# A change to a kernel

A Trainium2 kernel in raw Bass for eight cores. Each change is traced through the code before it is run; then its result is given, and at the end why.

## The inputs

From the reference program:

~~~python
D_MODEL = 2048
BATCH = 1
SEQ = 512
DEPTH = 1
D_MIX = D_MODEL
D_ATTN = D_MIX // 2
D_CONV = D_MIX - D_ATTN
ATTN_HEAD_DIM = 64
ATTN_VALUE_DIM = 2 * ATTN_HEAD_DIM
N_ATTN_HEADS = D_ATTN // ATTN_VALUE_DIM
QK_COLS = N_ATTN_HEADS * 2 * ATTN_HEAD_DIM
V_COLS = N_ATTN_HEADS * ATTN_VALUE_DIM
GLU_COLS = 2 * D_CONV
D_IN_PROJ = 2 * QK_COLS + V_COLS + GLU_COLS
CONV_WIDTH = 31
QUERY_BLOCK = 128
REL_BUCKETS = 32
REL_MAX_EXACT = REL_BUCKETS // 2
REL_MAX_DISTANCE = 128
PEER_HEADS = 8
PEER_N_KEYS = 128
PEER_N_EXPERTS = PEER_N_KEYS * PEER_N_KEYS
PEER_KEY_DIM = 256
PEER_HALF_DIM = PEER_KEY_DIM // 2
PEER_TOPK = 16
PEER_TOKEN_BLOCK = 128
LN_EPS = 1e-5
DEEPNORM_ALPHA = (2.0 * DEPTH) ** 0.25
DEEPNORM_BETA = (8.0 * DEPTH) ** -0.25
kernel_name = "hybrid_diffattn_conformer_peer_deepnorm"
_drawn_inputs = setup_inputs
def setup_inputs(seed: int = 0) -> dict:
    key = jax.random.key(seed)
    ks = jax.random.split(key, 24)
    f32 = jnp.float32
    nrm = lambda k, shape: jax.random.normal(k, shape, f32)
    L = DEPTH
    return {
        "x": nrm(ks[0], (BATCH, SEQ, D_MODEL)),
        "w_in": nrm(ks[1], (L, D_MODEL, D_IN_PROJ)) * D_MODEL ** -0.5,
        "b_glu": 0.02 * nrm(ks[2], (L, GLU_COLS)),
        "conv_w": nrm(ks[3], (L, CONV_WIDTH, D_CONV)) * CONV_WIDTH ** -0.5,
        "conv_b": 0.02 * nrm(ks[4], (L, D_CONV)),
        "conv_ln_g": 1.0 + 0.02 * nrm(ks[5], (L, D_CONV)),
        "conv_ln_b": 0.02 * nrm(ks[6], (L, D_CONV)),
        "lambda_q1": 0.1 * nrm(ks[7], (L, ATTN_HEAD_DIM)),
        "lambda_k1": 0.1 * nrm(ks[8], (L, ATTN_HEAD_DIM)),
        "lambda_q2": 0.1 * nrm(ks[9], (L, ATTN_HEAD_DIM)),
        "lambda_k2": 0.1 * nrm(ks[10], (L, ATTN_HEAD_DIM)),
        "subln_g": 1.0 + 0.02 * nrm(ks[11], (L, ATTN_VALUE_DIM)),
        "rel_bias": 0.1 * nrm(ks[12], (REL_BUCKETS, N_ATTN_HEADS)),
        "w_out": nrm(ks[13], (L, D_MIX, D_MODEL)) * (D_MIX ** -0.5) * DEEPNORM_BETA,
        "ln1_g": 1.0 + 0.02 * nrm(ks[14], (L, D_MODEL)),
        "ln1_b": 0.02 * nrm(ks[15], (L, D_MODEL)),
        "peer_wq": nrm(ks[16], (L, D_MODEL, PEER_HEADS * PEER_KEY_DIM)) * D_MODEL ** -0.5,
        "peer_keys": nrm(ks[17], (L, PEER_HEADS, 2, PEER_N_KEYS, PEER_HALF_DIM)) * PEER_HALF_DIM ** -0.5,
        "peer_u": nrm(ks[18], (L, PEER_N_EXPERTS, D_MODEL)) * D_MODEL ** -0.5,
        "peer_v": nrm(ks[19], (L, PEER_N_EXPERTS, D_MODEL)) * DEEPNORM_BETA,
        "ln2_g": 1.0 + 0.02 * nrm(ks[20], (L, D_MODEL)),
        "ln2_b": 0.02 * nrm(ks[21], (L, D_MODEL)),
    }
def setup_inputs(seed=0):
    import zlib
    import numpy as np
    out = dict(_drawn_inputs(seed))
    spreads = {}
    factors = {'b_glu': 2.91,
     'conv_ln_g': 2.832,
     'conv_ln_b': 3.117,
     'lambda_q2': 3.453,
     'lambda_k2': 5.172,
     'ln2_g': 8.247,
     'ln2_b': 7.945,
     'lambda_q1': 3.561,
     'lambda_k1': 4.627,
     'subln_g': 2.932}
    for name, (base, spread) in spreads.items():
        noise = np.random.default_rng([zlib.crc32(name.encode()), seed]).standard_normal(out[name].shape)
        drawn = base * np.exp(spread * noise) if base else spread * noise
        out[name] = __import__('jax').numpy.asarray(drawn.astype(out[name].dtype))
    for name, factor in factors.items():
        out[name] = (out[name] * factor).astype(out[name].dtype)
    return out
~~~

## The kernel

This version passes the check below. Parts that the changes do not touch are left out, as marked.

~~~python
import math
from contextlib import ExitStack
import numpy as np
import concourse.bass as bass
from concourse import mybir
from concourse.alu_op_type import AluOpType as ALU
F32 = mybir.dt.float32
F32R = mybir.dt.float32r
U32 = mybir.dt.uint32
ACT = mybir.ActivationFunctionType
AX_X = mybir.AxisListType.X
CORES = 8
P = 128
T = 512
OWN = T // CORES
D = 2048
KT = D // P
CB = 512
HEADS = 8
DH = 64
DC = 1024
CT = DC // P
TAPS = 31
HALO = TAPS - 1
CONV_T = HALO + OWN
CH_PAR = TAPS + 5
# ... lines 27 to 32 left out
EPS = 1e-5
# ... lines 34 to 37 left out
QK_COLS = HEADS * 2 * DH
V_COL0 = 2 * QK_COLS
GLU_COL0 = V_COL0 + HEADS * 2 * DH
# ... lines 41 to 43 left out
LK, UK = 4, 2
RAW_SLOTS = 6
HI_SLOTS = 6
KEY_SLOTS = 4
SLOT_BYTES = LK * 512 * 4
# ... lines 49 to 60 stand in the diff
    return LOADS[u // 2], 2 * LOADS[:u // 2].count(LOADS[u // 2]) + u % 2
U_WQ = at("W", 0)
WIDE = [u for u in range(UNITS) if unit(u)[0] in "GKX"]
# ... lines 64 to 68 left out
GLU_T_BANKS = (6, 7)
Q_BANKS = (4, 5)
QT_BANKS = (6, 4)
# ... lines 72 to 78 stand in the diff
LN_BANK = 7
QP_BANKS = (0, 1)
SC_BANKS = (6, 7)
# ... lines 82 to 85 left out
LAST_REST = ("G", 20)
TAIL_AT = ("G", 0)
# ... lines 88 to 108 left out
def follow(kind, n):
    v = at(kind, n)
    w = wide_before(v) + HI_SLOTS
    return WIDE[w] if w < len(WIDE) else max(v, WIDE[-1])
FREE_AT = ([-1, -3, -1] + [-2] * (RAW_SLOTS - 3) + [at("K", 12 + n // 2) for n in range(KEY_SLOTS)]
           + [at("O", 0)] + [at("O", 3)] * 3 + [at("O", 7)] + [at("K", 14)] * LATE_KEY_SLOTS + [at("X", 7)] * 2)
# ... lines 115 to 120 left out
    before = [max((k for k in range(l) if slots[k] == slots[l]), default=None) for l in range(len(slots))]
# ... lines 122 to 133 left out
    def wait(self, behind=0):
        if self.total > behind:
            self.eng.wait_ge(self.sem, self.total - behind)
def layer(nc, first_rows, x_tailT, x_restT, x_loads, x_own, par, lam_rows, weights, rel_bias_t,
# ... lines 138 to 141 left out
    def place(name, shape, dt, at=None):
        size = (int(np.prod(shape[1:])) * 4 + 31) // 32 * 32
        if at is None:
            at = top[0]
# ... lines 146 to 163 left out
    mixT = place("mixT", [P, KT, OWN], F32, X_TAIL)[0]
# ... lines 165 to 174 left out
    pad_s = pars[:, CT * CH_PAR + HALO + 1:CT * CH_PAR + HALO + 1 + T]
    ident = fixed("ident", [P, P], F32)
    alpha_id = fixed("alpha_id", [OWN, P], F32)
# ... lines 178 to 188 left out
    ms = fixed("ms", [P, HEADS // 2], F32)
# ... lines 190 to 228 left out
    sq_junk, e_ = place("sq_junk", [P, HEADS // 2, P], F32, HI + UK * CB * 4)[0::2]
# ... lines 230 to 263 left out
    with ctx:
        psum = ctx.enter_context(nc.psum_tensor("psum", [P, 8, CB], F32))
# ... lines 266 to 276 left out
        unit_used = sem("unit_used")
# ... lines 278 to 283 left out
        kT_ok, kT_late = sem("kT_ok"), sem("kT_late")
# ... lines 285 to 290 left out
        mix_conv, mix_attn = sem("mix_conv"), sem("mix_attn")
# ... lines 292 to 295 left out
        ms_ok, ms_std, ms_rec, attn_ok, attn_t = (sem(n) for n in (
# ... lines 297 to 299 left out
        ln_in, ln_stat, ln_halves, ln_step = sem("ln_in"), sem("ln_stat"), sem("ln_halves"), sem("ln_step")
# ... lines 301 to 331 left out
        def _(sp):
# ... lines 333 to 336 left out
            def load(l):
                s = slot_of[l]
                if load_before[l] is not None:
                    sp.wait_ge(unit_used, 2 * load_before[l] + 2)
                elif homes[s] == MISC:
                    sp.wait_ge(cl_mul, 1)
                elif homes[s] == EX:
                    sp.wait_ge(p_ps, HEADS)
                elif s in STAGE_SLOTS:
                    sp.wait_ge(stage_lo, 2 + UK * STAGE_SLOTS.index(s))
                    sp.wait_ge(stage_own, STAGE_SLOTS.index(s) + 1)
                elif s >= RAW_SLOTS:
                    sp.wait_ge(unit_used, FREE_AT[s] + 1)
# ... lines 350 to 368 left out
        def _(pool):
# ... lines 370 to 378 left out
            for half in range(2):
                nc.gpsimd.affine_select(out=pair_sum[:, :], in_=pair_sum[:, :], compare_op=ALU.not_equal, fill=1.0,
                                        base=-half * OWN, pattern=[[-1, OWN]], channel_multiplier=1).then_inc(consts, 1)
                pool.wait_ge(consts, 6 + half)
            def mask_bias(h):
                pool.wait_ge(bias_in[h % 2], 16 * (h // 2 + 1))
                b = bias_t[0:OWN, h % 2, :]
                nc.gpsimd.tensor_tensor(bias_t[OWN:P, h % 2, :], b, pad_s[0:OWN, :], ALU.add).then_inc(bias_ok, 1)
                pool.wait_ge(bias_ok, 2 * h + 1)
                nc.gpsimd.tensor_tensor(b, b, pad_s[0:OWN, :], ALU.add).then_inc(bias_ok, 1)
            def pick_rows():
                pool.wait_ge(unit_used, at("X", 5) + 1)
                pool.wait_ge(consts, 7)
                nc.gpsimd.tensor_copy(row_pick[:, :, :], ident[0:GB_ROWS, 0:GB_ROWS].unsqueeze(2).broadcast_to([GB_ROWS, GB_ROWS, OWN])).then_inc(pick_ok, 1)
            def last_columns():
# ... lines 394 to 396 left out
                nc.gpsimd.tensor_tensor(y[:, cols], y[:, cols], gb2[:, 0, cols], ALU.mult).then_inc(y_zg, 1)
                pool.wait_ge(y_zg, 1)
                nc.gpsimd.tensor_tensor(y[:, cols], y[:, cols], gb2[:, 1, cols], ALU.add).then_inc(y_pool, 1)
            def gather(table, slots, arrived, j):
                s = j % len(slots)
                if j < len(slots):
                    pool.wait_ge(unit_used, 2 * max(l for l in range(UNITS // 2) if slot_of[l] == slots[s]) + 2)
# ... lines 404 to 442 left out
        def _(act):
            def stage_high(kts):
                for kt in kts:
                    nc.scalar.activation(actT[:, kt, 0, :], stage_x(kt), ACT.Copy).then_inc(stage_hi, 1)
            def high(u):
# ... lines 448 to 462 left out
                if n >= HI_SLOTS:
                    act.wait_ge(unit_used, WIDE[n - HI_SLOTS] + 1)
# ... lines 465 to 473 left out
            def keep_keys(n, heads):
                act.wait_ge(unit_used, at("K", n) + 1)
                for h in heads:
                    nc.scalar.activation(kT[:, h, :], psum[:, K_BANKS[h % 4], :], ACT.Copy).then_inc(kT_ok, 1)
            def keep_glu(i, part):
                act.wait_ge(unit_used, at("G", (2 * i + part + 1) * BLOCK_UNITS - 1) + 1)
                if i:
                    act.wait_ge(glu_t, part + 1)
                nc.scalar.activation(glu_raw[:, part, :], psum[0:CONV_T, GLU_BANKS[2 * i + part], :], ACT.Copy).then_inc(glu_out, 1)
            def gate_sigmoid(i):
# ... lines 484 to 487 left out
                for c in range(4):
                    nc.scalar.activation(glu_sg[:, c, :], psum[:, GLU_T_BANKS[i], c * CONV_T:(c + 1) * CONV_T], ACT.Sigmoid,
                                         bias=chan[:, 4 * i + c, TAPS + 4:TAPS + 5]).then_inc(gate_sig, 1)
            def keep_queries(b):
                act.wait_ge(unit_used, at("Q", b * BLOCK_UNITS + BLOCK_UNITS - 1) + 1)
                if b:
                    act.wait_ge(q_t, 1)
                nc.scalar.activation(qs[:, :], psum[:, Q_BANKS[b], :], ACT.Copy, scale=DH ** -0.5).then_inc(qs_ok, 1)
            def conv_mean():
                act.wait_ge(cl_sum, 1)
                nc.scalar.activation(conv_mu[:, :], psum[:, CONV_BANK, 0:OWN], ACT.Copy, scale=1.0 / DC).then_inc(cl_mu, 1)
            def conv_squares():
                act.wait_ge(cl_sub, 1)
                nc.scalar.activation(conv_sq[:, :, :], conv_y[:, :, :], ACT.Square).then_inc(cl_sq, 1)
            def conv_deviation():
                act.wait_ge(cl_sum, 2)
                nc.scalar.activation(conv_std[:, :], psum[:, CONV_BANK, 0:OWN], ACT.Sqrt, scale=1.0 / DC, bias=EPS).then_inc(cl_std, 1)
            def conv_swish():
                act.wait_ge(cl_mul, 1)
                for ct in range(CT):
                    nc.scalar.activation(mixT[:, CT + ct, :], conv_y[:, ct, :], ACT.Silu, scale=chan[:, ct, TAPS + 1:TAPS + 2],
                                         bias=chan[:, ct, TAPS + 2:TAPS + 3]).then_inc(mix_conv, 1)
# ... lines 510 to 514 left out
            def first_biases():
# ... lines 516 to 518 left out
            def exps(h):
                act.wait_ge(at_max, h + 1)
                nc.scalar.activation(ex[:, h % 2, :], ex[:, h % 2, :], ACT.Exp, bias=neg_max[:, h:h + 1],
                                     accum_out=esum[:, h:h + 1]).then_inc(at_exp, 1)
                if h + 2 < HEADS:
# ... lines 524 to 528 left out
            def keep_px(n):
                b, c = divmod(n, 4)
                if c < 3:
                    act.wait_ge(px_ps, 3 * b + c + 1)
                else:
                    act.wait_ge(unit_used, at("X", 2 * b + 1) + 1)
# ... lines 535 to 552 stand in the diff
                act.dma_start(x1[:, HALF:D], x_own).then_inc(own_in, 16)
            def load_norm_rows():
                act.wait_ge(unit_used, at("X", 5) + 1)
                act.dma_start(gb_rows_s[:, :], gb_rows).then_inc(gb_in, 16)
            def keep_last_norm():
                act.wait_ge(gb2_ps, 4)
                for part in range(2):
                    for b in range(2):
                        nc.scalar.activation(gb2[:, part, b * CB:(b + 1) * CB], psum[:, GB2_BANKS[part][b], :], ACT.Copy).then_inc(gb2_ok, 1)
            def load_sub_keys():
                act.wait_ge(unit_used, at("V", KT - 1) + 1)
                act.dma_start(keysT[:, :, :], keys_t).then_inc(keys_in, 16)
            def first_deviation():
                act.wait_ge(ln_square, 1)
                nc.scalar.activation(ln_rstd[:, :], ln_var[:, :], ACT.Sqrt, bias=EPS).then_inc(ln_std, 1)
            def last_norm():
                act.wait_ge(y_var, 1)
                nc.scalar.activation(y_own[2][:, :], y_own[1][:, :], ACT.Sqrt, bias=EPS).then_inc(y_std, 1)
                act.wait_ge(y_shift, 1)
                act.wait_ge(gelu_ok, SLOTS)
                cols = slice(LAST_CUTS[2], HALF)
                nc.scalar.activation(y[:, cols], psum[:, ACC[1], LAST_CUTS[2] - CB:HALF - CB], ACT.Identity,
                                     scale=y_own[2][:, :], bias=y_own[3][:, :]).then_inc(y_z, 1)
# ... lines 576 to 587 left out
            def keep_queries2(g):
                act.wait_ge(unit_used, U_WQ + (g + 1) * BLOCK_UNITS)
# ... lines 590 to 601 left out
            def then(kind, n, task, *args):
                after[at(kind, n)].append(lambda: task(*args))
            def when_used(kind, n, task, *args):
                after[follow(kind, n)].append(lambda: task(*args))
            then("G", 1, load_parameters)
# ... lines 607 to 614 stand in the diff
            then("K", 7, keep_glu, 1, 1)
            then("K", 7, keep_queries, 0)
            then("K", 7, keep_keys, 7, range(0, 4))
# ... lines 618 to 639 left out
            for n in range(KT):
                then("X", min(n // 4 * 2 + 3, 7), keep_px, n)
                if n == 7:
# ... lines 643 to 651 stand in the diff
            for g in range(3):
                then("W", (9, 21, 29)[g], keep_queries2, g)
            then("W", 10, x1_copy)
            then("W", 12, gate_exp, 0)
# ... lines 656 to 670 left out
            nc.scalar.activation(ms[:, 1:2], ms[:, 0:1], ACT.Sqrt)
# ... lines 672 to 674 left out
        def _(pe):
            def parts(u):
                return hi[:, wide_before(u) % HI_SLOTS, :, :], unit_low(u)
            def key_unit(u, r):
                w = parts(u)
                for kk in range(UK):
                    kt = r * UK + kk
                    if kt < STAGED:
                        pe.wait_ge(stage_lo, kt + 1)
# ... lines 684 to 688 left out
                    for c in range(4):
                        for n, (wi, ai) in enumerate(PRODUCTS):
                            last = nc.tensor.matmul(psum[:, K_BANKS[c], :], w[wi][:, kk, c * P:(c + 1) * P], actT[:, kt, ai, :],
                                                    start=(kt == 0 and n == 0), stop=(kt == KT - 1 and n == 2))
                last.then_inc(unit_used, 1)
            def key_pair_unit(u, pair, r):
                w = [p.rearrange("p j (h c) -> p (j h) c", h=2) for p in parts(u)]
                for kk in range(2 * UK):
                    kt = r * 2 * UK + kk
                    for c in range(2):
                        if kt == 0:
                            pe.wait_ge(kT_ok, 2 * pair + c + 1)
                        for n, (wi, ai) in enumerate(PRODUCTS):
                            last = nc.tensor.matmul(psum[:, K_BANKS[2 * pair + c], :], w[wi][:, kk, c * P:(c + 1) * P], actT[:, kt, ai, :],
                                                    start=(kt == 0 and n == 0), stop=(kt == KT - 1 and n == 2))
                last.then_inc(unit_used, 1)
            def glu_unit(u, b, r):
                w = parts(u)
                for kk in range(UK):
                    kt = r * UK + kk
                    if kt == STAGED:
                        pe.wait_ge(tail_lo, 1)
                    if b >= 2 and kt == 0:
                        pe.wait_ge(glu_out, b - 1)
                    for n, (wi, ai) in enumerate(PRODUCTS):
                        last = nc.tensor.matmul(psum[0:CONV_T, GLU_BANKS[b], :], actT[:, kt, ai, T - CONV_T:T], w[wi][:, kk, :],
                                                start=(kt == 0 and n == 0), stop=(kt == KT - 1 and n == 2))
                last.then_inc(unit_used, 1)
            def own_unit(u, kt0, bank, lhs, first, end):
# ... lines 718 to 722 left out
                last.then_inc(unit_used, 1)
            def query_unit(u, b, r):
# ... lines 725 to 729 left out
                own_unit(u, r * UK, Q_BANKS[b], lambda kt: x_tail[:, kt, TAIL - OWN:TAIL], r == 0, r == BLOCK_UNITS - 1)
            def map_unit(u, b, r):
                if r % 2 == 0:
                    return
                if b == 0:
                    pe.wait_ge(p_lo, HEADS)
                for c in range(4):
# ... lines 737 to 740 left out
                    for kk in range(LK):
                        v = u - 1 + kk // UK
                        wide = (hi[:, wide_before(v) % HI_SLOTS, kk % UK, c * P:(c + 1) * P], unit_low(v)[:, kk % UK, c * P:(c + 1) * P])
                        for m, (wi, ai) in enumerate(PRODUCTS):
                            last = nc.tensor.matmul(psum[:, bank, :], wide[wi], (pT_hi, pT_lo)[ai][:, kk, :],
                                                    start=(kk == 0 and m == 0), stop=(kk == LK - 1 and m == 2))
                            if c == 3 and m == 2 and kk % UK == UK - 1:
                                last.then_inc(unit_used, 1)
                    if c < 3:
                        last.then_inc(px_ps, 1)
# ... lines 751 to 760 stand in the diff
                    kt = r * UK + kk
                    if b == 0:
# ... lines 763 to 771 stand in the diff
                l = u * UK // LK
# ... lines 773 to 780 stand in the diff
                                            start=(part == 0 and r == 0), stop=(part == 1 and r == CT - 1))
                last.then_inc(unit_used, 1)
            def wq_unit(u, i, r):
                if i == 0:
                    pe.wait_ge(x1T_ok, r // 4 + 1)
                own_unit(u, query_tile(r), ACC[i], lambda kt: x1T[:, kt, :], r == 0, r == BLOCK_UNITS - 1)
            def glu_transposes(i, part):
                pe.wait_ge(glu_out, 2 * i + part + 1)
                if part:
                    pe.wait_ge(gate_sig, 4 * i + 4)
                for c in range(4):
                    last = nc.tensor.transpose(psum[:, GLU_T_BANKS[i], c * CONV_T:(c + 1) * CONV_T],
                                               glu_raw[:, part, c * P:(c + 1) * P], ident[0:CONV_T, 0:CONV_T])
# ... lines 794 to 804 left out
            def logits(h):
# ... lines 806 to 811 left out
                else:
                    pe.wait_ge(kT_late, h - 5)
                nc.tensor.matmul(psum[:, LOGIT_BANK, :], qblk[:, h, :], kT[:, h, :], start=True, stop=True).then_inc(logit_ok, 1)
            def turn_maps(h):
# ... lines 816 to 818 left out
                else:
                    pe.wait_ge(conv_in_ok, 2)
                for k in range(T // P):
# ... lines 822 to 830 stand in the diff
                for _ in range(n):
                    nc.tensor.matmul(psum[:, bank, 0:P], ones[:, :], ones[:, :], start=True, stop=True)
            def norm_rows(row, bank):
# ... lines 834 to 836 left out
            def first_norm_rows(part):
                pe.wait_ge(gb_in, 16)
                pe.wait_ge(pick_ok, 1)
                for b in range(2):
                    norm_rows(4 * part + 2 * b, GB1_BANKS[part][b]).then_inc(gb1_ok, 1)
            def last_norm_rows():
                for part in range(2):
                    for b in range(2):
                        norm_rows(8 + 4 * part + 2 * b, GB2_BANKS[part][b]).then_inc(gb2_ps, 1)
# ... lines 846 to 857 left out
            def scores(g):
# ... lines 859 to 866 left out
                for r in range(4):
                    half, sub = divmod(r, 2)
                    head = half * PH // 2 + g
                    last = nc.tensor.matmul(psum[half * OWN:(half + 1) * OWN, SC_BANKS[g % 2], (g // 2 * 2 + sub) * NK:(g // 2 * 2 + sub + 1) * NK],
                                            qpT[:, g % 2, r, :], keysT[:, 2 * head + sub, :], start=True, stop=True)
                last.then_inc(sc_ps, 1)
# ... lines 873 to 879 stand in the diff
            then("K", 7, turn_queries, 0)
            then("K", 8, logits, 0)
# ... lines 882 to 894 left out
            then("K", 15, turn_maps, 5)
            then("K", 15, logits, 6)
# ... lines 897 to 908 stand in the diff
            then("W", 28, scores, 2)
            pe.wait_ge(consts, 2)
            keep_clock(20, GLU_BANKS[0])
            pe.wait_ge(consts, 7)
            for u in range(UNITS):
# ... lines 914 to 917 left out
                kind, n = unit(u)
                if kind == "G":
                    glu_unit(u, n // BLOCK_UNITS, n % BLOCK_UNITS)
                elif kind == "K" and n < BLOCK_UNITS:
                    key_unit(u, n)
                elif kind == "K":
                    key_pair_unit(u, (n - BLOCK_UNITS) // 4, n % 4)
                elif kind == "Q":
                    query_unit(u, n // BLOCK_UNITS, n % BLOCK_UNITS)
                elif kind == "X":
                    map_unit(u, n // 2, n)
                elif kind == "V":
                    value_unit(u, *value_part(n))
# ... lines 931 to 937 stand in the diff
            def add_rows(j):
                pe.wait_ge(spread_ok, j + 1)
# ... lines 940 to 958 left out
            for b in range(2):
                for h in range(2):
                    nc.tensor.matmul(psum[h * OWN:(h + 1) * OWN, ACC[b], :], alpha_id[:, 0:OWN],
                                     x1[0:OWN, (2 * h + b) * CB:(2 * h + b + 1) * CB], start=True, stop=False)
            for j in range(SLOTS):
                add_rows(j)
                if j == SLOTS - 3:
                    keep_clock(10, QP_BANKS[0])
            join_halves()
        @block.vector
        def _(dve):
            def stage_low(kts):
                for kt in kts:
                    dve.wait_ge(stage_hi, kt + 1)
                    nc.vector.tensor_tensor(actT[:, kt, 1, :], stage_x(kt), actT[:, kt, 0, :].bitcast(F32), ALU.subtract).then_inc(stage_lo, 1)
# ... lines 974 to 1012 left out
            def lambda_sums():
                nc.vector.tensor_tensor(lam_pr[:, :, :], lam_in[:, 0:4:2, :], lam_in[:, 1:4:2, :], ALU.mult).then_inc(lam_step, 1)
                dve.wait_ge(lam_step, 1)
                nc.vector.reduce_sum(lam_s[:, :], lam_pr[:, :, :], AX_X).then_inc(lam_step, 1)
                nc.vector.tensor_scalar(sub_g, sub_g, 1.0 - LAMBDA_INIT, None, ALU.mult).then_inc(lam_step, 1)
            def map_signs():
                dve.wait_ge(lam_exp, 1)
                nc.vector.tensor_tensor(neg_lam[:, :], lam_s[:, 1:2], lam_s[:, 0:1], ALU.subtract).then_inc(lam_step, 1)
                nc.vector.memset(alpha_id[:, :], 0.0).then_inc(lam_step, 1)
                dve.wait_ge(lam_step, 5)
                dve.wait_ge(consts, 7)
                nc.vector.tensor_scalar(alpha_id[:, 0:OWN], ident[0:OWN, 0:OWN], ALPHA, None, ALU.mult).then_inc(alpha_ok, 1)
                nc.vector.memset(sign[0:OWN, :], 1.0).then_inc(lam_step, 1)
                nc.vector.tensor_scalar(sign[OWN:P, :], neg_lam[OWN:P, :], -LAMBDA_INIT, None, ALU.add).then_inc(lam_step, 1)
            def glu_value(i):
                half = slice(4 * i, 4 * i + 4)
                dve.wait_ge(glu_t, 2 * i + 2)
                dve.wait_ge(gate_sig, 4 * i + 4)
                for c in range(4):
                    nc.vector.scalar_tensor_tensor(conv_in[:, 4 * i + c, :], psum[:, GLU_T_BANKS[i], c * CONV_T:(c + 1) * CONV_T],
                                                   chan[:, 4 * i + c, TAPS + 3:TAPS + 4], glu_sg[:, c, :], ALU.add, ALU.mult).then_inc(glu_step, 1)
                dve.wait_ge(glu_step, 4 * i + 4)
                nc.vector.tensor_tensor(conv_in[:, half, 0:HALO], conv_in[:, half, 0:HALO],
                                        valid.unsqueeze(1).broadcast_to([P, 4, HALO]), ALU.mult).then_inc(conv_in_ok, 1)
            conv = Steps(dve, conv_step)
            def conv_taps(i, t0, t1):
                half = slice(4 * i, 4 * i + 4)
# ... lines 1040 to 1057 left out
            def query_blocks(b):
# ... lines 1059 to 1061 left out
                for m in range(2):
                    rows = slice(m * DH, (m + 1) * DH)
                    last = nc.vector.reduce_sum(qblk[rows, 4 * b:4 * b + 4, m * OWN:(m + 1) * OWN], both[rows, :, :, :], AX_X)
                last.then_inc(qblk_ok, 1)
            def over_channels(t):
                return t[:, :].unsqueeze(1).broadcast_to([P, CT, OWN])
# ... lines 1068 to 1078 left out
            def conv_scale():
                dve.wait_ge(cl_std, 1)
                nc.vector.reciprocal(conv_std[:, :], conv_std[:, :]).then_inc(cl_rstd, 1)
                dve.wait_ge(cl_rstd, 1)
                nc.vector.tensor_tensor(conv_y[:, :, :], conv_y[:, :, :], over_channels(conv_std), ALU.mult).then_inc(cl_mul, 1)
# ... lines 1084 to 1092 left out
            def map_weights(h):
                dve.wait_ge(at_exp, h + 1)
                nc.vector.reciprocal(rsum[:, h:h + 1], esum[:, h:h + 1]).then_inc(at_rec, 1)
# ... lines 1096 to 1098 left out
                nc.vector.tensor_scalar(jmat[:, h % 2, :], pair_sum[:, :], rsum[:, h:h + 1], sign[:, :], ALU.mult, ALU.mult).then_inc(map_w, 1)
            def map_low(h):
                dve.wait_ge(p_hi, h + 1)
                heads = slice(h * OWN, (h + 1) * OWN)
                nc.vector.tensor_tensor(pT_lo[:, :, heads], psum[:, TURN_BANK, 0:4 * OWN].rearrange("p (k t) -> p k t", k=4),
                                        pT_hi[:, :, heads].bitcast(F32), ALU.subtract).then_inc(p_lo, 1)
            def keep_late_keys():
# ... lines 1106 to 1125 stand in the diff
                dve.wait_ge(ln_in, b + 1)
                nc.vector.bn_stats(ln_stats[:, b, :], cols).then_inc(ln_stat, 1)
            def first_norm():
# ... lines 1129 to 1136 left out
                nc.vector.scalar_tensor_tensor(ln_var[:, :], ln_dev[:, :], ln_dev[:, :], var, ALU.mult, ALU.add).then_inc(ln_square, 1)
                step(nc.vector.tensor_copy(ln_mean[:, :], mean))
                dve.wait_ge(ln_std, 1)
                step(nc.vector.reciprocal(ln_rstd[:, :], ln_rstd[:, :]))
                for b in range(2):
                    cols = slice(b * CB, (b + 1) * CB)
                    dve.wait_ge(gb1_ok, 3 + b)
                    step.wait(b)
                    step(nc.vector.scalar_tensor_tensor(x1[:, cols], x1[:, cols], ln_mean[:, :], psum[:, GB1_BANKS[0][b], :], ALU.subtract, ALU.mult))
                    step.wait()
                    nc.vector.scalar_tensor_tensor(x1[:, cols], x1[:, cols], ln_rstd[:, :], psum[:, GB1_BANKS[1][b], :], ALU.mult, ALU.add).then_inc(ln_y, 1)
# ... lines 1148 to 1175 left out
            def route_head(g):
# ... lines 1177 to 1194 left out
                for half in range(2):
                    rank = bass.AP(pick_f, half * TOPK, [[2 * TOPK, P], [1, TOPK], [0, TOPK]])
                    places = bass.AP(iota_top, 0, [[TOPK, P], [0, TOPK], [1, TOPK]])
                    route(nc.vector.tensor_tensor(one[half], rank, places, ALU.is_equal))
                for half in range(2):
                    names = bass.AP(top_f, half * TOPK, [[2 * TOPK, P], [0, TOPK], [1, TOPK]])
                    route.wait(1)
                    route(nc.vector.tensor_tensor(one[half], one[half], names, ALU.mult))
                for half in range(2):
                    route.wait(1)
                    route(nc.vector.reduce_sum(ij[:, half, :], one[half], AX_X))
                route.wait()
                route(nc.vector.scalar_tensor_tensor(name_f[:, :], ij[:, 0, :], float(NK), ij[:, 1, :], ALU.mult, ALU.add))
                route.wait()
                s = slice(g * TOPK, (g + 1) * TOPK)
# ... lines 1210 to 1213 left out
            def gates(g):
# ... lines 1215 to 1218 left out
                route(nc.vector.reciprocal(gsum[:, 1:2], gsum[:, 0:1]))
                route.wait()
                nc.vector.tensor_scalar(e, e, gsum[:, 1:2], None, ALU.mult).then_inc(gate_ok, 1)
            def dot(j):
# ... lines 1223 to 1225 left out
                nc.vector.scalar_tensor_tensor(row, row, 1.0, x1[:, :], ALU.mult, ALU.mult, accum_out=dots[:, j:j + 1]).then_inc(dot_ok, 1)
            def spread_weight(j):
# ... lines 1228 to 1231 left out
                nc.vector.tensor_scalar(spread[:, j % SPREADS, :], pair_sum[:, :], gelu[:, j:j + 1], gate[:, j:j + 1],
                                        ALU.mult, ALU.mult).then_inc(spread_ok, 1)
            after = {u: [] for u in range(UNITS)}
            def then(kind, n, task, *args):
                after[at(kind, n)].append(lambda: task(*args))
            def when_used(kind, n, task, *args):
                after[follow(kind, n)].append(lambda: task(*args))
            then("G", 6, bias_by_distance)
            then("G", 7, lambda_sums)
            then("G", 13, map_signs)
            then("G", 23, glu_value, 0)
            then("G", 25, conv_taps, 0, 0, 4)
# ... lines 1244 to 1256 stand in the diff
            then("K", 13, query_blocks, 1)
            then("K", 13, map_weights, 1)
            then("K", 13, map_low, 0)
            then("K", 13, softmax_start, 2)
            then("K", 13, conv_taps, 1, 18, 23)
# ... lines 1262 to 1264 left out
            then("K", 15, conv_taps, 1, 23, 27)
# ... lines 1266 to 1268 left out
            then("K", 15, conv_taps, 1, 27, 31)
# ... lines 1270 to 1281 left out
            then("X", 1, softmax_start, 7)
            then("X", 1, map_weights, 6)
            then("X", 1, map_weights, 7)
# ... lines 1285 to 1293 stand in the diff
            for u in range(FIRST_LATE):
                window_parts(u, tail_low, rest_low)
                if u in WIDE:
# ... lines 1297 to 1333 left out
            nc.vector.scalar_tensor_tensor(y_own[1][:, :], y_own[0][:, :], y_own[0][:, :], var, ALU.mult, ALU.add).then_inc(y_var, 1)
            last(nc.vector.tensor_copy(y_mv[:, 0:1], mean))
            dve.wait_ge(y_std, 1)
            last(nc.vector.reciprocal(y_own[2][:, :], y_own[2][:, :]))
            last.wait()
            nc.vector.scalar_tensor_tensor(y_own[3][:, :], y_mv[:, 0:1], -1.0, y_own[2][:, :], ALU.mult, ALU.mult).then_inc(y_shift, 1)
            dve.wait_ge(gb2_ok, 4)
            for n in range(2):
                cols = slice(LAST_CUTS[n], LAST_CUTS[n + 1])
                if n == 1:
                    dve.wait_ge(y_z, 1)
                last(nc.vector.scalar_tensor_tensor(y[:, cols], psum[:, ACC[n], 0:LAST_CUTS[n + 1] - LAST_CUTS[n]], y_mv[:, 0:1], gb2[:, 0, cols],
                                                    ALU.subtract, ALU.mult))
                last.wait()
                nc.vector.scalar_tensor_tensor(y[:, cols], y[:, cols], y_own[2][:, :], gb2[:, 1, cols], ALU.mult, ALU.add).then_inc(y_cols, 1)
def in_slot_order(rows):
    return rows.reshape(-1, P, rows.shape[1]).transpose(1, 0, 2).reshape(P, LK * CB)
def weight_loads(w_in, w_out, wq):
    loads = []
    for l, kind in enumerate(LOADS):
        n = 2 * LOADS[:l].count(kind)
        b, r = divmod(n, BLOCK_UNITS)
        w, col = w_in, 0
        if kind == "X":
            continue
        if kind == "G":
            b, col = (2, 0, 3, 1)[b], GLU_COL0
        elif kind == "K" and n < BLOCK_UNITS:
            col = QK_COLS
        elif kind == "K":
            row, col = n % 4 * LK * P, QK_COLS + CB + (n - BLOCK_UNITS) // 4 * CB // 2
            loads.append(in_slot_order(w[row:row + 2 * LK * P, col:col + CB // 2]))
            continue
# ... lines 1367 to 1373 stand in the diff
        row, col = r * UK * P, col + b * CB
        if kind == "W":
# ... lines 1376 to 1378 left out
def kernel(x, w_in, b_glu, conv_w, conv_b, conv_ln_g, conv_ln_b, lambda_q1, lambda_k1, lambda_q2, lambda_k2, subln_g,
# ... lines 1380 to 1383 left out
    channels = np.concatenate([np.asarray(conv_w)[0], np.asarray(conv_b), np.asarray(conv_ln_g), np.asarray(conv_ln_b),
                               np.asarray(b_glu)[0].reshape(2, DC)]).reshape(CH_PAR, CT, P).transpose(2, 1, 0).reshape(P, CT * CH_PAR)
    by_pairs = np.asarray(peer_wq).reshape(D, 2, PH // 2, CB // 2).transpose(0, 2, 1, 3).reshape(D, D)
    shared = {
        "weights": weight_loads(np.asarray(w_in)[0], np.asarray(w_out)[0], by_pairs), "peer_u": peer_u, "peer_v": peer_v,
        "lam_rows": np.broadcast_to(np.concatenate([np.asarray(a) for a in (lambda_q1, lambda_k1, lambda_q2, lambda_k2)]), (P, 4, DH)),
# ... lines 1390 to 1396 left out
    for c in range(CORES):
# ... lines 1398 to 1400 left out
        turned = window.T.reshape(KT, P, T).transpose(1, 0, 2)
# ... lines 1402 to 1406 left out
        par = np.concatenate([channels, np.broadcast_to(halo_row, (P, HALO)), np.asarray(subln_g)[0][:, None],
                              np.broadcast_to(pad_row, (P, T))], axis=1)
        first = [np.concatenate([turned[:, kt, :] for kt in range(2)] + [k_first[:, 0:UK * CB]], axis=1),
                 np.concatenate([k_first[:, UK * CB:]] + [turned[:, kt, :] for kt in range(2, STAGED)], axis=1)]
# ... lines 1411 to 1414 left out
    args = {n: nc.dram_tensor(n, a.shape, F32, kind="ExternalInput").ap() for n, a in in_maps[0].items()}
    out = nc.dram_tensor("out", (OWN, D), F32, kind="ExternalOutput").ap()
# ... lines 1417 to 1419 left out
~~~

## The check

Each version is built for the chip and then run in the instruction-level simulator with its race detector on. The run must end, and the outputs must be finite and agree with the reference within bounds. A version can fail by a data race, a semaphore race, a deadlock, NaN or inf, wrong values, a read of memory that it has not written, or a refusal by the build. The simulator fills memory that was never written with NaN and refuses most reads of bytes that still belong to an earlier tile.

## Change 1, to the kernel above

~~~diff
--- before.py
+++ after.py
@@ -49,12 +49,16 @@
 LATE_KEY_SLOTS = 2
 ROOMS = RAW_SLOTS + KEY_SLOTS + 7 + LATE_KEY_SLOTS
 BLOCK_UNITS = KT // UK
-LOADS = ("KGGGGG" * 2 + "KGG" + "GQ" * 4 + "K" + "QQKQQKKK" + "O" * 5 + "XOXVVXVVXVVVVOO" + "A" * 8 + "W" * 16)
+LOADS = ("KGGG" + "KGGGGGGG" + "KGG" + "GQ" * 4 + "K" + "QQKQQKKK" + "O" * 5 + "XOXVVXVVOXOVVVV" + "A" * 8 + "W" * 16)
 UNITS = len(LOADS) * LK // UK
 def query_tile(r):
     return (0, 8, 4, 12)[r // 2] + r % 2 * UK
 def value_part(n):
-    return n // 2 % 2, n // 4 * 2 + n % 2
+    if n < KT // 2:
+        return n // 2 % 2, n // 4 * 2 + n % 2
+    return (n - KT // 2) // 4, KT // 4 + n % 4
+def attention_part(n):
+    return n // 4 % 2, n // 8 * 4 + n % 4
 def at(kind, n):
     return 2 * [l for l, k in enumerate(LOADS) if k == kind][n // 2] + n % 2
 def unit(u):
@@ -72,7 +76,7 @@
 CONV_BANK, LOGIT_BANK, TURN_BANK = 4, 6, 7
 PX_BANKS = (0, 1)
 PX_KEPT = 8
-PV_BANK = 7
+PV_BANKS = (7, 3)
 AT_BANK = 6
 ACC = (5, 4, 3, 2)
 X1_BANKS = (6, 7, 0, 1)
@@ -535,18 +539,21 @@
                 if n >= PX_KEPT:
                     act.wait_ge(unit_used, at("V", 4 * (b - 2) + 3) + 1)
                 nc.scalar.activation(pxT[:, n % PX_KEPT, :], psum[:, PX_BANKS[n % len(PX_BANKS)], :], ACT.Copy).then_inc(px_ok, 1)
-            def head_squares():
+            def root_table():
                 nc.scalar.activation(ms[:, 0:1], rsum[:, 0:1], ACT.Sqrt).then_inc(ms_ok, 1)
+            def head_squares(half):
                 act.wait_ge(ms_ok, 1)
-                act.wait_ge(unit_used, at("V", KT - 1) + 1)
-                for i in range(HEADS // 2):
-                    nc.scalar.activation(sq_junk[:, i, :], psum[:, PV_BANK, i * P:(i + 1) * P], ACT.Square,
-                                         accum_out=ms[:, i:i + 1]).then_inc(ms_ok, 1)
-                act.wait_ge(ms_ok, HEADS // 2 + 1)
-                nc.scalar.activation(ms[:, :], ms[:, :], ACT.Sqrt, scale=1.0 / P, bias=EPS).then_inc(ms_std, 1)
-            def keep_attn():
-                act.wait_ge(attn_t, 1)
-                nc.scalar.activation(mixT[:, 0:HEADS, :], psum[:, AT_BANK, :].rearrange("p (k t) -> p k t", k=HEADS),
+                act.wait_ge(unit_used, at("V", (11, 15)[half]) + 1)
+                for i in range(2):
+                    n = 2 * half + i
+                    nc.scalar.activation(sq_junk[:, n, :], psum[:, PV_BANKS[half], i * P:(i + 1) * P], ACT.Square,
+                                         accum_out=ms[:, n:n + 1]).then_inc(ms_ok, 1)
+                act.wait_ge(ms_ok, 2 * half + 3)
+                pair = ms[:, 2 * half:2 * half + 2]
+                nc.scalar.activation(pair, pair, ACT.Sqrt, scale=1.0 / P, bias=EPS).then_inc(ms_std, 1)
+            def keep_attn(half):
+                act.wait_ge(attn_t, half + 1)
+                nc.scalar.activation(mixT[:, 4 * half:4 * half + 4, :], psum[:, AT_BANK, 2 * half * P:2 * (half + 1) * P].rearrange("p (k t) -> p k t", k=4),
                                      ACT.Copy, scale=sub_g).then_inc(mix_attn, 1)
             def load_residual():
                 act.wait_ge(unit_used, at("X", 3) + 1)
@@ -607,8 +614,8 @@
             then("G", 10, store_bias)
             then("G", 11, lambda_exp)
             when_used("G", 7, keep_glu, 0, 0)
-            when_used("K", 2, gate_sigmoid, 0)
-            when_used("K", 3, first_biases)
+            when_used("G", 10, gate_sigmoid, 0)
+            when_used("G", 11, first_biases)
             when_used("G", 15, keep_glu, 0, 1)
             then("G", 27, keep_glu, 1, 0)
             then("K", 6, gate_sigmoid, 1)
@@ -643,9 +650,12 @@
                     then("X", 7, load_residual)
                 if n == 11:
                     then("X", 7, load_norm_rows)
-            then("V", 15, head_squares)
+            then("V", 11, root_table)
+            then("V", 11, head_squares, 0)
+            then("V", 15, keep_attn, 0)
+            then("V", 15, head_squares, 1)
             then("V", 15, load_sub_keys)
-            then("O", 15, keep_attn)
+            then("V", 15, keep_attn, 1)
             then("W", 5, first_deviation)
             for b in range(2):
                 then("W", 5, keep_x1T, b)
@@ -751,10 +761,11 @@
             def value_unit(u, b, r):
                 w = unit_raw(u)
                 l = u * UK // LK
-                if b == 0 and r == 0:
+                if r == 0:
                     pe.wait_ge(alpha_ok, 1)
+                    pe.wait_ge(kT_late, 2)
                     for half in range(2):
-                        nc.tensor.matmul(psum[half * OWN:(half + 1) * OWN, PV_BANK, :], alpha_id[:, OWN:P], pad_s[0:OWN, :],
+                        nc.tensor.matmul(psum[half * OWN:(half + 1) * OWN, PV_BANKS[b], 0:2 * P], alpha_id[:, OWN:P], pad_s[0:OWN, 0:2 * P],
                                          start=True, stop=False)
                 pe.wait_ge(raw_in[slot_of[l]], 16 * slot_of[:l + 1].count(slot_of[l]))
                 for kk in range(UK):
@@ -763,9 +774,9 @@
                         pe.wait_ge(px_ok, kt + 1)
                     for c in range(4):
                         h = 4 * b + c
-                        last = nc.tensor.matmul(psum[c % 2 * OWN:(c % 2 + 1) * OWN, PV_BANK, h // 2 * P:(h // 2 + 1) * P],
+                        last = nc.tensor.matmul(psum[c % 2 * OWN:(c % 2 + 1) * OWN, PV_BANKS[b], c // 2 * P:(c // 2 + 1) * P],
                                                 pxT[:, kt % PX_KEPT, h * OWN:(h + 1) * OWN], w[:, kk, c * P:(c + 1) * P],
-                                                start=False, stop=(kt == KT - 1 and h >= HEADS - 2))
+                                                start=False, stop=(kt == KT - 1 and c >= 2))
                 last.then_inc(unit_used, 1)
             def rows_unit(u, part, b, r):
                 w = unit_raw(u)
@@ -773,8 +784,8 @@
                 if part == 0 and r == 0:
                     pe.wait_ge(mix_conv, CT)
                     pe.wait_ge(qs_ok, 2)
-                if part == 1 and r == 0:
-                    pe.wait_ge(mix_attn, 1)
+                if part == 1 and b == 0 and r % 4 == 0:
+                    pe.wait_ge(mix_attn, r // 4 + 1)
                 pe.wait_ge(raw_in[slot_of[l]], 16 * slot_of[:l + 1].count(slot_of[l]))
                 for h in range(2):
                     last = nc.tensor.matmul(psum[h * OWN:(h + 1) * OWN, ACC[b], :], mixT[:, (CT if part == 0 else 0) + r, :], w[:, h, :],
@@ -822,9 +833,9 @@
                     last = nc.tensor.matmul(psum[:, TURN_BANK, k * OWN:(k + 1) * OWN], ex[:, h % 2, k * P:(k + 1) * P], jmat[:, h % 2, :],
                                             start=True, stop=True)
                 last.then_inc(p_ps, 1)
-            def attn_transposes():
-                for i in range(HEADS // 2):
-                    pe.wait_ge(attn_ok, i // 2 + 1)
+            def attn_transposes(half):
+                pe.wait_ge(attn_ok, half + 1)
+                for i in (2 * half, 2 * half + 1):
                     last = nc.tensor.transpose(psum[:, AT_BANK, i * P:(i + 1) * P], attn[:, i * P:(i + 1) * P], ident[:, :])
                 last.then_inc(attn_t, 1)
             def keep_clock(n, bank):
@@ -873,7 +884,7 @@
             after = {u: [] for u in range(UNITS)}
             def then(kind, n, task, *args):
                 after[at(kind, n)].append(lambda: task(*args))
-            then("K", 2, glu_transposes, 0, 0)
+            then("G", 10, glu_transposes, 0, 0)
             then("G", 19, glu_transposes, 0, 1)
             then("G", 27, glu_transposes, 1, 0)
             then("K", 6, glu_transposes, 1, 1)
@@ -897,12 +908,14 @@
             then("O", 2, logits, 7)
             then("O", 5, turn_maps, 6)
             then("O", 7, turn_maps, 7)
-            then("O", 15, attn_transposes)
+            then("V", 14, attn_transposes, 0)
+            then("A", 7, attn_transposes, 1)
             then("A", 15, first_norm_rows, 0)
             then("A", 15, join_first)
             then("A", 15, first_norm_rows, 1)
+            then("A", 15, keep_clock, 7, PV_BANKS[0])
             then("A", 15, x1_transposes, 0)
-            then("A", 15, keep_clock, 2, PV_BANK)
+            then("A", 15, keep_clock, 2, PV_BANKS[0])
             then("W", 1, x1_transposes, 1)
             then("W", 7, scores, 0)
             then("W", 20, scores, 1)
@@ -931,7 +944,7 @@
                 elif kind == "W":
                     wq_unit(u, n // BLOCK_UNITS, n % BLOCK_UNITS)
                 else:
-                    rows_unit(u, "OA".index(kind), n // CT, n % CT)
+                    rows_unit(u, "OA".index(kind), *(attention_part(n) if kind == "A" else divmod(n, CT)))
                 for task in after[u]:
                     task()
             scores(3)
@@ -1106,20 +1119,20 @@
                 dve.wait_ge(unit_used, at("K", 15) + 1)
                 for h in (6, 7):
                     nc.vector.tensor_copy(kT[:, h, :], psum[:, K_BANKS[h % 4], :]).then_inc(kT_late, 1)
-            def head_norm():
-                dve.wait_ge(ms_std, 1)
-                nc.vector.reciprocal(ms[:, :], ms[:, :]).then_inc(ms_rec, 1)
-                dve.wait_ge(ms_rec, 1)
+            def head_norm(half):
+                pair = slice(2 * half, 2 * half + 2)
+                dve.wait_ge(ms_std, half + 1)
+                nc.vector.reciprocal(ms[:, pair], ms[:, pair]).then_inc(ms_rec, 1)
+                dve.wait_ge(ms_rec, half + 1)
                 a3 = attn[:, :].rearrange("p (h c) -> p h c", c=P)
-                for i in (0, 2):
-                    nc.vector.tensor_tensor(a3[:, i:i + 2, :], psum[:, PV_BANK, i * P:(i + 2) * P].rearrange("p (h c) -> p h c", c=P),
-                                            ms[:, i:i + 2].unsqueeze(2).broadcast_to([P, 2, P]), ALU.mult).then_inc(attn_ok, 1)
+                nc.vector.tensor_tensor(a3[:, pair, :], psum[:, PV_BANKS[half], 0:2 * P].rearrange("p (h c) -> p h c", c=P),
+                                        ms[:, pair].unsqueeze(2).broadcast_to([P, 2, P]), ALU.mult).then_inc(attn_ok, 1)
             def halves_factor():
                 dve.wait_ge(p_ps, HEADS)
                 nc.vector.tensor_scalar(half_sum, pair_sum[:, :], 0.5, None, ALU.mult).then_inc(half_ok, 1)
             def add_mix(b):
                 cols = x1[:, b * CB:(b + 1) * CB]
-                dve.wait_ge(unit_used, at("A", CT * b + CT - 1) + 1)
+                dve.wait_ge(unit_used, at("A", 4 * b + 11) + 1)
                 dve.wait_ge(own_in, 16)
                 nc.vector.scalar_tensor_tensor(cols, x1[:, HALF + b * CB:HALF + (b + 1) * CB], ALPHA, psum[:, ACC[b], :],
                                                ALU.mult, ALU.add).then_inc(ln_in, 1)
@@ -1244,13 +1257,13 @@
             then("G", 27, conv_taps, 0, 4, 8)
             then("G", 29, conv_taps, 0, 8, 12)
             then("G", 31, conv_taps, 0, 12, 14)
-            then("K", 7, conv_taps, 0, 14, 29)
+            then("K", 7, conv_taps, 0, 14, 26)
             then("K", 7, glu_value, 1)
             then("K", 7, query_blocks, 0)
-            then("K", 9, conv_taps, 0, 29, 31)
-            then("K", 9, conv_taps, 1, 0, 5)
+            then("K", 9, conv_taps, 0, 26, 31)
+            then("K", 9, conv_taps, 1, 0, 2)
             then("K", 11, softmax_start, 0)
-            then("K", 11, conv_taps, 1, 5, 11)
+            then("K", 11, conv_taps, 1, 2, 11)
             then("K", 11, map_weights, 0)
             then("K", 11, softmax_start, 1)
             then("K", 11, conv_taps, 1, 11, 18)
@@ -1285,9 +1298,10 @@
             then("X", 1, map_low, 6)
             then("X", 1, map_low, 7)
             then("X", 1, halves_factor)
-            then("V", 15, head_norm)
+            then("V", 11, head_norm, 0)
+            then("V", 15, head_norm, 1)
             for b in range(2):
-                then("A", CT * b + CT - 1, add_mix, b)
+                then("A", 4 * b + 11, add_mix, b)
             then("W", 2, first_norm)
             then("W", 7, join_queries2, 0)
             then("W", 11, route_head, 0)
@@ -1367,7 +1381,7 @@
         elif kind == "V":
             (b, r), col = value_part(n), V_COL0
         elif kind in "OA":
-            b, r = divmod(n, CT)
+            b, r = attention_part(n) if kind == "A" else divmod(n, CT)
             tiles = [w_out[(kt + (CT if kind == "O" else 0)) * P:][:P, h * HALF + b * CB:][:, :CB] for kt in (r, r + 1) for h in range(2)]
             loads.append(in_slot_order(np.concatenate(tiles)))
             continue
~~~

### Trace

1. Hunks in order.
- `LOADS`: the second K load moves from index 6 to 4; O6 and O7 move in among X and V. `value_part` changes for n >= 8; `attention_part` is new.
- `PV_BANK` 7 becomes `PV_BANKS = (7, 3)`.
- ACT: `head_squares` and `keep_attn` are split in halves, with a `root_table`; counts of `ms_ok`, `ms_std`, `attn_t`, `mix_attn` change. `gate_sigmoid` and `first_biases` follow G10 and G11.
- PE: `value_unit` opens two banks and waits `kT_late`; `rows_unit` waits `mix_attn` in halves; `attn_transposes(half)`; glu transposes after G10; a new `keep_clock, 7, PV_BANKS[0]` after A15.
- DVE: `head_norm(half)`, `add_mix` waits, conv tap splits.
- Host: A weights follow `attention_part`.

2. Are the load counts kept? K is 1+1+1+1+4 = 8 loads. G is 3+7+2+4 = 16, Q is 8, and the tail "XOXVVXVVOXOVVVV" has X 4, O 3, V 8, so O is 5+3 = 8. All equal the old counts, and `UNITS` is unchanged.

3. Does the earlier K load break the window order? K2 is now unit 8 and needs kt 4 and 5. The lines that schedule the window's splits are left out, so this cannot be settled. G7 becomes unit 11; `keep_glu(0,0)` follows wide unit 17, whose high part needs unit 11 used. PE waits `glu_out` 1 after unit 14 (G10). `gate_sigmoid(0)` follows unit 20, whose high part needs unit 14 used, and PE's transposes come right after unit 14. No cycle appears among printed waits.

4. Value order. n = 0..7 gives (0,0),(0,1),(1,0),(1,1),(0,2),(0,3),(1,2),(1,3). n = 8..11 gives b=0, r=4..7; n = 12..15 gives b=1, r=4..7. Each load covers an even n and n+1 with r and r+1 of one b, on both sides. `keep_px(8..11)` overwrites pxT slots 0..3 after V3, which has finished kt 0..3 for both b; `keep_px(12..15)` waits V7, kt 4..7 for both. Only b=0 waits `px_ok`; V8..V11 reach `px_ok` 16 before any b=1 unit of the second half. This order holds.

5. Could X2 wait on X3's load? `keep_px(8)` runs after ACT's high part of X7, which needs X3's raw data, and X2's third product needs bank 0 freed by it. Three loads (V2, V3, O6) now lie between X2 and X3. The slot assignment is left out, but there are 19 rooms; no printed line makes X3's slot depend on X2.

6. PSUM bits of the value sums. With r == 0, n=0 opens bank 7 and n=2 opens bank 3. Each opens both partition halves over columns 0:256 with a zero stationary operand (`alpha_id[:, OWN:P]`, memset to 0), `start=True`. Later matmuls use c // 2 * P, columns 0..255, `start=False`. The PSUM page of the Trainium skill says a first matmul clears the whole bank in its quadrants and later ones add where bits are set, so each sum is whole. Bank 3 is an old K bank candidate; `pe.wait_ge(kT_late, 2)` orders the last DVE copies before the opening. `ACC[2]` is 3 too, but wq block 2 comes long after `attn_ok` 2 at A7.

7. Head statistics. `head_squares(0)` waits V11, then `ms_ok` 1 (root) and 3; half 1 waits 5. `ms_std` goes 1, 2; `head_norm` waits half + 1; `ms_rec` 1, 2. While ACT and DVE read bank 7, PE writes bank 3 (V12..V15). `sq_junk` lies in hi; X7 is used before V8, so hi is idle. What shares bytes with `attn` is left out.

8. Transposes and A. PE at V14 waits `attn_ok` 1 and writes bank 6, columns 0:256. A0 waits `mix_attn` 1, so ACT's read of bank 6 is over before the A7 transposes write columns 256:512. A8 (b=0, r=4) waits `mix_attn` 2, which ACT gives after `attn_t` 2. A parts run (0,0..3),(1,0..3),(0,4..7),(1,4..7); `add_mix` waits 4b+11, that is A11 for b=0 and A15 for b=1, each the last of its block. Host weights use the same function. Correct.

9. Conv taps: half 0 gets 14..26 and 26..31, half 1 gets 0..2, 2..11, 11..18. All taps are covered once, in order.

10. The added clock keeper. After A15 PE now runs `first_norm_rows 0`, `join_first`, `first_norm_rows 1`, `keep_clock 7` in bank 7, `x1_transposes 0`, `keep_clock 2`. Its body is `nc.tensor.matmul(psum[:, bank, 0:P], ones[:, :], ones[:, :], start=True, stop=True)`, with no wait. Who else uses bank 7 there? `LN_BANK = 7` stands among the constants. The body of `join_first` is left out. What the printed lines show: `half_sum` is `pair_sum` times 0.5, a factor for averaging the halves' statistics on PE, and DVE's `first_norm` adds `var` to `ln_dev` squared, then runs `step(nc.vector.tensor_copy(ln_mean[:, :], mean))`. That fits `mean` and `var` being a PSUM result of `join_first` in `LN_BANK`.

11. Does anything order those DVE reads before the seven matmuls? `first_norm_rows(1)` waits only `gb_in` 16 and `pick_ok` 1, both long met, and increments `gb1_ok`. The first PE wait that could follow DVE's norm is in `x1_transposes(0)`, whose input is the normalised x1; the new task stands before it. The old two-matmul keeper stood after it, so `mean` had been read by then. Now the keeper can write bank 7 while DVE still reads `mean` and `var`: the copy of `mean` comes only after `ln_square`, and PE has just a few row products in between. The PSUM page of the Trainium skill says a TensorE write and a VectorE read in one bank and quadrant at once raise a collision, nothing arbitrating. Columns 0:P probably hold those statistics as well, so they could be replaced by 128.0.

12. Weighing. The value split, the halves and the reorder trace clean on printed lines; the window schedule for K2 stays unseen. The keeper in bank 7, placed between the join and the reads of its result, has no ordering wait, provided that `join_first` uses `LN_BANK`. The forecast is a data race on PSUM bank 7 between the `keep_clock` matmuls and `first_norm`; wrong values would only follow behind it.

Verdict before the run: it fails with a data race (chance of passing: 22 in 100).

### Result

The version failed with a data race.

~~~text
PsumBankConflict: PSUM bank conflict (core 0): DVE READ(psum) and the earlier PE WRITE(psum) both use PSUM bank 7, partitions 0-31, and nothing orders them: the earlier instruction is PE instruction #1102 and engine DVE is only synchronized with PE instructions through #1092.
Prior Instruction I-2778 :  PE Matmult out=[dt.float32@psum_set+3584:[[4096, 128], [1, 128]]] in=[dt.float32@ones_72_set:[[128, 128], [1, 128]], dt.float32@ones_72_set:[[128, 128], [1, 128]]] start_tensor_calc=True stop_tensor_calc=True tile_size=(128, 128) tile_position=(0, 0) 
Current Instruction I-3936 : DVE TensorTensor wait:S[ln_halves]>=1 out=[dt.float32@ln_dev_86_set:[[1, 128], [1, 1]]] in=[dt.float32@ln_mv_85_set:[[2, 128], [1, 1]], dt.float32@psum_set+3584:[[4096, 128], [1, 1]]] op=AluOpType.subtract  update:S[ln_step]++1
~~~

## Trying a fix

Step 11 found this fault: PE #1102 is a `keep_clock` matmul at `psum` offset 3584, bank 7; the DVE subtract behind `ln_halves` reads there, synchronized only through #1092. The keeper can follow a PE wait on the finished norm; the old keeper's place behind `x1_transposes` 0 has one.

~~~diff
--- before.py
+++ after.py
@@ -914,6 +914,6 @@
             then("A", 15, join_first)
             then("A", 15, first_norm_rows, 1)
+            then("A", 15, x1_transposes, 0)
             then("A", 15, keep_clock, 7, PV_BANKS[0])
-            then("A", 15, x1_transposes, 0)
             then("A", 15, keep_clock, 2, PV_BANKS[0])
             then("W", 1, x1_transposes, 1)
~~~

All nine keeper matmuls now stand where the two stood in the passing kernel, behind the transposes' likely wait for the normalised `x1`, so the reads of bank 7 are over. No semaphore count or space changes, and seven more writes of the same columns need no new order. The remaining risk is a later fault that the stop at bank 7 hid, such as the values of the reordered A weights, which traced clean. Chance of passing: 90 in 100.

The patched version passed the check.

The run confirms that nothing at the new place races; the patched version was not run on a chip. The patch cures the fault without adding a wait. It gives up the seven products between the join and the transposes, where PE likely waits for the norm. The try's "has one" guesses at the left-out wait in `x1_transposes`, though the passing kernel supports it. Another bank could keep the old place, but `GB1_BANKS` is left out.

## Why change 1 failed

The PSUM page of the Trainium skill decides the case: two engines that use one bank and quadrant need ordering between them. By that page two such accesses at the same time raise `PSUM_COLLISION` on a chip, and a colliding read mostly returns wrong data. Before the change the only keeper at this place was the one of two products, and it stood behind `x1_transposes(0)`.

The trace in hindsight. The forecast was right: steps 10 and 11 named the added keeper, bank 7 and the reads in `first_norm`. One detail of step 7 is false: it puts the V11 wait of `head_squares(0)` before `ms_ok` 1, while the code waits `ms_ok` 1 first, then V11, then 3; nothing turns on it.

The recount agrees on 8 K, 16 G, 8 Q, 8 O, 4 X and 8 V loads, G7 as unit 11, G10 as unit 14, `ms_ok` waits 3 and 5, and `add_mix` waits A11 and A15.

Step 10 inferred that the joined statistics lie in `LN_BANK`; the message settles that DVE reads bank 7 there, at its first column, in the subtract into `ln_dev`, which stands in left-out lines. Step 11's wait inside `x1_transposes` rests on left-out lines. Steps 3 and 5 left the window schedule and the slot of X3 open; the patched version, which only moves one line, ends, so neither deadlocks in the simulator. The trace named no second fault, and the run showed none.

To carry over. When filler matmuls are added to keep the PE clock up, list every read and write by another engine of the PSUM bank, in the quadrants they write, and see that each is ordered before or after them. Whatever they overwrite in the bank that is still needed must have been read before they start. A bank free at the old place may hold live statistics at the new one.
